# A change to a kernel

A Trainium2 kernel in raw Bass. Each change is traced through the code before it is run; then its result is given, and at the end why.

## The inputs

From the reference program:

~~~python
D_MODEL = 1024
BATCH = 1
SEQ = 256
DEPTH = 2
CONV_CH = D_MODEL // 2
CONV_KERNEL = 31
HEAD_DIM = 64
N_HEADS = (D_MODEL // 2) // HEAD_DIM
ATTN_WIDTH = N_HEADS * HEAD_DIM
MOBA_BLOCK = 256
MOBA_TOPK = 3
Q_CHUNK = 128
NUM_BUCKETS = 32
MAX_DISTANCE = 2048
D_FF = ((int(8 * D_MODEL / 3) + 255) // 256) * 256
FFN_CONV = 3
EPS = 1e-6
IN_WIDTH = 2 * CONV_CH + 3 * ATTN_WIDTH + 2 * D_MODEL
IN_SPLITS = (CONV_CH, 2 * CONV_CH, 2 * CONV_CH + ATTN_WIDTH, 2 * CONV_CH + 2 * ATTN_WIDTH,
             2 * CONV_CH + 3 * ATTN_WIDTH, 2 * CONV_CH + 3 * ATTN_WIDTH + D_MODEL)
kernel_name = "hybrid_conformer_moba_gated_trunk"
_drawn_inputs = setup_inputs
def setup_inputs(seed: int = 0) -> dict:
    key = jax.random.key(seed)
    ks = jax.random.split(key, 24)
    f32 = jnp.float32
    def nrm(k, shape, scale):
        return jax.random.normal(k, shape, f32) * scale
    L, D, C, A, F = DEPTH, D_MODEL, CONV_CH, ATTN_WIDTH, D_FF
    return {
        "x": nrm(ks[0], (BATCH, SEQ, D), 1.0),
        "c": nrm(ks[1], (BATCH, D), 1.0),
        "ada_w": nrm(ks[2], (L, D, 6 * D), 0.5 * D ** -0.5),
        "ada_b": nrm(ks[3], (L, 6 * D), 0.02),
        "norm1_g": 1.0 + nrm(ks[4], (L, D), 0.05),
        "w_in": nrm(ks[5], (L, D, IN_WIDTH), D ** -0.5),
        "conv_w": nrm(ks[6], (L, CONV_KERNEL, C), CONV_KERNEL ** -0.5),
        "conv_b": nrm(ks[7], (L, C), 0.02),
        "conv_ln_g": 1.0 + nrm(ks[8], (L, C), 0.05),
        "conv_ln_b": nrm(ks[9], (L, C), 0.02),
        "q_norm_g": 1.0 + nrm(ks[10], (L, HEAD_DIM), 0.05),
        "k_norm_g": 1.0 + nrm(ks[11], (L, HEAD_DIM), 0.05),
        "w_pa": nrm(ks[12], (L, C, D), C ** -0.5),
        "w_pb": nrm(ks[13], (L, A, D), A ** -0.5),
        "w_o": nrm(ks[14], (L, D, D), D ** -0.5),
        "norm2_g": 1.0 + nrm(ks[15], (L, D), 0.05),
        "w_up": nrm(ks[16], (L, D, 2 * F), D ** -0.5),
        "ffn_conv_w": nrm(ks[17], (L, FFN_CONV, 2 * F), FFN_CONV ** -0.5),
        "ffn_conv_b": nrm(ks[18], (L, 2 * F), 0.02),
        "w_down": nrm(ks[19], (L, F, D), F ** -0.5),
        "rel_bias": nrm(ks[20], (N_HEADS, NUM_BUCKETS), 0.5),
    }
def setup_inputs(seed=0):
    import zlib
    import numpy as np
    out = dict(_drawn_inputs(seed))
    spreads = {}
    factors = {'norm1_g': 5.975,
     'conv_b': 8.0,
     'conv_ln_g': 7.045,
     'conv_ln_b': 8.0,
     'q_norm_g': 8.0,
     'k_norm_g': 8.0,
     'ffn_conv_b': 7.095,
     'rel_bias': 2.958}
    for name, (base, spread) in spreads.items():
        noise = np.random.default_rng([zlib.crc32(name.encode()), seed]).standard_normal(out[name].shape)
        drawn = base * np.exp(spread * noise) if base else spread * noise
        out[name] = __import__('jax').numpy.asarray(drawn.astype(out[name].dtype))
    for name, factor in factors.items():
        out[name] = (out[name] * factor).astype(out[name].dtype)
    return out
~~~

## The kernel

This version passes the check below. Parts that the changes do not touch are left out, as marked.

~~~python
import math
from contextlib import ExitStack
import numpy as np
import concourse.bass as bass
from concourse import mybir
F32 = mybir.dt.float32
F32R = mybir.dt.float32r
BF16 = mybir.dt.bfloat16
ALU = mybir.AluOpType
ACT = mybir.ActivationFunctionType
AX = mybir.AxisListType
P = 128
D = 1024
T = 256
DEPTH = 2
CONV_CH = D // 2
TAPS = 31
HD = 64
HEADS = (D // 2) // HD
BUCKETS = 32
MAX_DISTANCE = 2048
D_FF = ((int(8 * D / 3) + 255) // 256) * 256
FTAPS = 3
EPS = 1e-6
KD = D // P
KC = CONV_CH // P
TT = T // P
PAIRS = D_FF // (2 * P)
KF = 2 * D_FF // P
CH = 2048
MASKED = -1.0e30
QKV = (0, 1, 4, 5, 6, 7)
CONV = (2, 3, 8, 9)
N_GATE = 10
N_PB = 18
N_PA = 20
N_WO = 22
N_FFN = 26
N_SPLIT = N_FFN + 3 * PAIRS
ADA_GROUPS = 6 * D // 512
ADA_FIRST = 4
ADA_LAST = 2
ADA_AFTER = 7
N_ADA = 2 * ADA_GROUPS
RAW_SLOTS = 6
SPLIT_SLOTS = 3
LOOKAHEAD = 2
def ada_group_after(n):
    g = ADA_FIRST + (n - ADA_AFTER) // 2
    if n >= ADA_AFTER and (n - ADA_AFTER) % 2 == 0 and g < ADA_GROUPS - ADA_LAST:
        return g
    return None
def stream_order():
    order = [("ada", a) for a in range(2 * ADA_FIRST)]
    order.insert(-2, ("split", 0))
    for n in range(N_SPLIT):
        if n > 0:
            order.append(("split", n))
        g = ada_group_after(n)
        if g is not None:
            order += [("ada", 2 * g), ("ada", 2 * g + 1)]
        if n == N_FFN - 1:
            order += [("ada", a) for a in range(2 * (ADA_GROUPS - ADA_LAST), 2 * ADA_GROUPS)]
    return order
ORDER = stream_order()
N_RAW = len(ORDER)
RAW_OF = {what: r for r, what in enumerate(ORDER)}
FFN_ROUNDS = (PAIRS - 1) // 2
R_LOOP = RAW_OF[("split", N_FFN + 2)] + RAW_SLOTS
USES = [sum(r % RAW_SLOTS == s for r in range(N_RAW)) for s in range(RAW_SLOTS)]
V_G1 = 0
V_G2 = V_G1 + KD
V_CW = V_G2 + KD
V_CB = V_CW + TAPS * KC
V_LG = V_CB + KC
V_LB = V_LG + KC
V_QG = V_LB + KC
V_KG = V_QG + 1
V_FW = V_KG + 1
V_FB = V_FW + FTAPS * KF
V_AB = V_FB + KF
NV = V_AB + 6 * KD
M_SH1, M_SC1, M_GA1, M_SH2, M_SC2, M_GA2 = (KD * i for i in range(6))
TABLE = 2 * T - P - 1
CONV_OPS = [(tap, t) for half in (0, 2) for tap in range(TAPS) for t in (half, half + 1)]
CONV_FROM = 4
CONV_SHARES = [8, 0, 4, 12, 14, 10, 10, 10, 10, 10, 9, 9, 9, 9]
N_ATTEND = 7
CONV_BANKS = (2, 3, 0, 1)
def conv_share(n):
    at = n - CONV_FROM
    if not 0 <= at < len(CONV_SHARES):
        return []
    return range(sum(CONV_SHARES[:at]), sum(CONV_SHARES[:at + 1]))
assert sum(CONV_SHARES) == len(CONV_OPS)
def trunk(nc, stream, x_in, c_in, packs_in, rel_in, onehot_in, ident_in, out):
    ctx = ExitStack()
    with ctx:
        def sb(name, shape, dt=F32):
            return ctx.enter_context(nc.sbuf_tensor(name, shape, dt))
        def sem(name):
            return ctx.enter_context(nc.semaphore(name))
# ... lines 103 to 108 left out
        work = sb("work", [P, KD, T])
# ... lines 110 to 133 left out
        vec = sb("vec", [P, NV])
        mod = sb("mod", [P, 6 * KD])
        gs = sb("gs", [P, 2, KD])
        qg8 = sb("qg8", [P, 1])
# ... lines 138 to 154 left out
        table_dram = nc.dram_tensor("table_scratch", (HEADS, TABLE), F32, kind="Internal").ap()
        def bias_of(h, cols):
            whole = bias[:, h, :]
            return bass.AP(tensor=whole.tensor, offset=whole.offset + T - 1 - cols.start,
                           ap=[whole.ap[0], [-1, cols.stop - cols.start]])
        bank = [ctx.enter_context(nc.psum_tensor(f"bank{i}", [P, 512], F32)) for i in range(8)]
# ... lines 161 to 167 left out
        mod_done = sem("mod_done")
        vec_done = sem("vec_done")
        gs_done = sem("gs_done")
# ... lines 171 to 236 left out
        def raw_need(L, r, uses_more=0):
            return L * (16 * USES[r % RAW_SLOTS]) + (16 * (r // RAW_SLOTS + 1) + 16 * uses_more)
        def wo_place(j, t):
            if (j, t) == (3, 1):
                return 5, slice(0, T)
            return (2 + j) % 4, slice(t * T, (t + 1) * T)
# ... lines 243 to 245 left out
            def fetch(r_of_all, slot):
                sp.dma_start(raw[slot][:, :], stream[r_of_all, :, :]).then_inc(raw_full[slot], 16)
# ... lines 248 to 294 left out
                def power(i):
                    pool.wait_ge(stat_ev, L * 3 + (i + 1))
                    nc.gpsimd.tensor_tensor(rstd[:, :], stat[:, :], neg_half[:, 0:TT],
                                            ALU.pow).then_inc(rstd_done, 1)
# ... lines 299 to 306 left out
        def _(act):
# ... lines 308 to 313 left out
            with act.Fori(0, DEPTH) as L:
                def split(n, it=0):
                    slot = n % SPLIT_SLOTS
                    r = RAW_OF[("split", n)]
                    act.wait_ge(raw_full[r % RAW_SLOTS], raw_need(L, r, it))
                    if n >= SPLIT_SLOTS:
                        act.wait_ge(used, L * N_SPLIT + it * RAW_SLOTS + (n + 1 - SPLIT_SLOTS))
                    else:
                        act.wait_ge(vec_done, L + 1)
                    nc.scalar.activation(w_hi[slot][:, :], raw[r % RAW_SLOTS][:, :],
                                         ACT.Copy).then_inc(hi_done, 1)
                def rows(g):
                    act.wait_ge(ada_used, L * N_ADA + 2 * (g + 1))
                    if g < ADA_FIRST:
                        dst, src = ada_rows_a[:, g, :], bank[g]
                    elif g < ADA_GROUPS - 1:
                        act.wait_ge(modt, L * ADA_GROUPS + g)
                        dst, src = ada_rows_b[:, :], bank[7]
                    else:
                        dst, src = ada_rows_c, bank[6]
                    nc.scalar.activation(dst, src[:, :], ACT.Copy).then_inc(row_ev, 1)
                def squares(i):
                    for c in range(0, KD, 2):
                        act.wait_ge(x_upd, L * (2 * KD) + (i * KD + c + 2))
                        nc.scalar.activation(work[:, c:c + 2, :], x[:, c:c + 2, :],
                                             ACT.Square).then_inc(sq_x, 1)
                def high_h(i):
                    act.wait_ge(gs_done, L * 3 + (1 if i == 0 else 3))
                    for c in range(KD):
                        act.wait_ge(xn_done, L * 8 + i * 4 + c // 2 + 1)
                        shift = (M_SH1 if i == 0 else M_SH2) + c
                        nc.scalar.activation(h_hi[:, c, :], work[:, c, :], ACT.Identity,
                                             bias=mod[:, shift:shift + 1],
                                             scale=gs[:, i, c:c + 1]).then_inc(hi_h, 1)
                squares(0)
                for g in range(ADA_FIRST - 1):
                    rows(g)
                split(0)
                rows(ADA_FIRST - 1)
                high_h(0)
                split(1)
                def conv_gate(j):
                    act.wait_ge(used, L * N_SPLIT + CONV[2 * j + 1] + 1)
                    if j == 0:
                        act.wait_ge(modt, L * ADA_GROUPS + ADA_FIRST)
                    nc.scalar.activation(gates[:, 2 * j:2 * j + 2, :],
                                         bank[CONV_BANKS[2 * j + 1]][:, :].rearrange("p (a t) -> p a t", a=2),
                                         ACT.Sigmoid).then_inc(cg_sig, 1)
                def qk_squares(m):
                    act.wait_ge(used, L * N_SPLIT + QKV[2 * m + 1] + 1)
                    for tt in range(TT):
                        if m == 1:
                            act.wait_ge(qk_red, L * 2 * TT + tt + 1)
                        nc.scalar.activation(lin[:, 2 * tt:2 * tt + 2, :],
                                             bank[tt][:, :].rearrange("p (a t) -> p a t", a=2),
                                             ACT.Square).then_inc(qk_sq, 1)
                def qk_copy(m):
                    if m == 0:
                        act.wait_ge(gs_done, L * 3 + 2)
                    for b in range(2):
                        act.wait_ge(qk_tr, L * 4 + 2 * m + b + 1)
                        dst = (qT if m == 0 else kT)[:, 2 * b:2 * b + 2, :]
                        gain = qg8[:, 0:1] if m == 0 else vec[:, V_KG:V_KG + 1]
                        nc.scalar.activation(dst, bank[4 + b][:, :].rearrange("p (a t) -> p a t", a=2),
                                             ACT.Copy, scale=gain).then_inc(qk_ev, 1)
                def v_copy():
                    act.wait_ge(used, L * N_SPLIT + QKV[5] + 1)
                    for tt in range(TT):
                        nc.scalar.activation(v_tok[:, tt, :], bank[2 + tt][:, :], ACT.Copy).then_inc(v_ev, 1)
                def gate_copy(j, func):
                    act.wait_ge(used, L * N_SPLIT + N_GATE + j + 1)
                    if j < 2:
                        act.wait_ge(glu_done, L * 2 + 2)
                    nc.scalar.activation(gates[:, 2 * j:2 * j + 2, :],
                                         bank[(2 + j) % 4][:, :].rearrange("p (a t) -> p a t", a=2),
                                         func).then_inc(gate_ev, 1)
                def exponentials(t):
                    act.wait_ge(max_done, L * HEADS + t + 1)
                    nc.scalar.activation(probs[:, t % 2, 0:P], probs[:, t % 2, 0:P], ACT.Exp,
                                         bias=row_max[:, t, 0:1], accum_out=row_sum[:, t, 0:1])
                    nc.scalar.activation(probs[:, t % 2, P:3 * P], probs[:, t % 2, P:3 * P], ACT.Exp,
                                         bias=row_max[:, t, 1:2],
                                         accum_out=row_sum[:, t, 1:2]).then_inc(exp_done, 1)
                def attend(t):
                    act.wait_ge(pt_mm, L * (HEADS + 1) + t)
                    if t >= 2:
                        hh = t - 2
                        act.wait_ge(inv_done, L * HEADS + hh + 1)
                        for tt in range(TT):
                            last = nc.scalar.activation(
                                o_tok[:, tt, hh * HD:(hh + 1) * HD],
                                bank[5][:, 3 * P + tt * HD:3 * P + (tt + 1) * HD],
                                ACT.Copy, scale=row_inv[:, hh, tt:tt + 1])
                    if t <= HEADS:
                        last = nc.scalar.activation(pT[:, (t - 1) % 2, :], bank[5][:, 0:3 * P], ACT.Copy)
                    last.then_inc(pt_ev, 1)
                def ln_squares():
                    act.wait_ge(cen_done, L + 1)
                    nc.scalar.activation(lin[:, :, :], acc[:, :, :], ACT.Square).then_inc(sq_ln, 1)
                def ln_tail():
                    act.wait_ge(cn_done, L + 1)
                    for t in range(KC):
                        nc.scalar.activation(lin[:, t, :], acc[:, t, :], ACT.Sigmoid,
                                             bias=vec[:, V_LB + t:V_LB + t + 1],
                                             scale=vec[:, V_LG + t:V_LG + t + 1]).then_inc(ln_sig, 1)
                    for t in range(KC):
                        act.wait_ge(a_done, L * KC + t + 1)
                        nc.scalar.activation(a_hi[:, t, :], acc[:, t, :], ACT.Copy).then_inc(a_hi_done, 1)
                def gate_sigmoids():
                    for part in (gates[:, 0:KD, :], gates[:, KD:KD + 2, :]):
                        nc.scalar.activation(part, part, ACT.Sigmoid).then_inc(gate_sig, 1)
                def o_high():
                    for b in range(2):
                        act.wait_ge(o_tr, L * 2 + b + 1)
                        nc.scalar.activation(o_hi[:, 2 * b:2 * b + 2, :],
                                             bank[4 + b][:, :].rearrange("p (a t) -> p a t", a=2),
                                             ACT.Copy).then_inc(o_hi_done, 1)
                def m_high(i):
                    act.wait_ge(m_done, L * 4 + i + 1)
                    nc.scalar.activation(h_hi[:, 2 * i:2 * i + 2, :], gates[:, 2 * i:2 * i + 2, :],
                                         ACT.Copy).then_inc(m_hi_done, 1)
                for n in range(N_FFN):
                    turn = n - N_ATTEND
                    if n == 18:
                        ln_squares()
                    if n == N_WO - 1:
                        m_high(2)
                        m_high(3)
                    split(n + LOOKAHEAD)
                    if n == 4:
                        qk_copy(0)
                    if n == 7:
                        qk_copy(1)
                    if n == 16:
# ... lines 448 to 461 left out
                        gate_copy(n - N_GATE, ACT.Copy if n < 15 else ACT.Sigmoid)
                    g = ada_group_after(n)
                    if g is not None:
                        rows(g)
                    if 1 <= turn <= HEADS + 1:
                        attend(turn)
                    if n == N_PA:
                        m_high(0)
                        m_high(1)
                squares(1)
                rows(ADA_GROUPS - 2)
                split(N_FFN + 2)
                rows(ADA_GROUPS - 1)
                high_h(1)
                split(N_FFN + 3)
                def ffn(i, first, parity, opening=False):
                    for s in range(2):
                        act.wait_ge(used, L * N_SPLIT + (first + s + 1))
                        if s == 0 and not opening:
                            act.wait_ge(f_lo_done, L * PAIRS + i)
                        for t in range(2):
                            col = 2 * i + t + s * (KF // 2)
                            b = bank[2 * parity + s]
                            nc.scalar.activation(u[:, 2 * s + t, :], b[:, t * T:(t + 1) * T], ACT.Identity,
                                                 bias=at(V_FB, col), scale=at(V_FW + 2 * KF, col)).then_inc(u_ev, 1)
                    act.wait_ge(u_conv, L * 8 * PAIRS + i * 8 + 8)
                    nc.scalar.activation(u[:, 2:4, :], u[:, 2:4, :], ACT.Silu).then_inc(u_silu, 1)
                    act.wait_ge(f_done, L * PAIRS + i + 2)
                    nc.scalar.activation(f_hi[:, parity, :, :], u[:, 0:2, :], ACT.Copy).then_inc(f_hi_done, 1)
                def at(base, col):
                    if isinstance(col, int):
                        return vec[:, base + col:base + col + 1]
                    return vec[:, bass.ds(col + base, 1)]
# ... lines 495 to 510 left out
        def _(dve):
# ... lines 512 to 520 left out
            with dve.Fori(0, DEPTH) as L:
                def split(n, it=0):
                    slot = n % SPLIT_SLOTS
                    r = RAW_OF[("split", n)]
                    dve.wait_ge(hi_done, L * N_SPLIT + it * RAW_SLOTS + n + 1)
                    nc.vector.tensor_tensor(w_lo[slot][:, :], raw[r % RAW_SLOTS][:, :],
                                            w_hi[slot][:, :].bitcast(F32), ALU.subtract).then_inc(lo_done, 1)
                def mean_square(i, width, b):
                    dve.wait_ge(stat_mm, L * 3 + i + 1)
                    nc.vector.tensor_scalar(stat[:, :], bank[b][:, 256:256 + TT], 1.0 / width, EPS,
                                            ALU.mult, ALU.add).then_inc(stat_ev, 1)
                def diagonal(i):
                    dve.wait_ge(rstd_done, L * 3 + i + 1)
                    for tt in range(TT):
                        last = nc.vector.tensor_scalar(diag[:, tt, :], ident[:, :], rstd[:, tt:tt + 1], None,
                                                       ALU.mult)
                    last.then_inc(diag_done, 1)
                def scale_x(i):
                    dve.wait_ge(bcast, L * 3 + (1 if i == 0 else 3))
                    for c in range(0, KD, 2):
                        nc.vector.tensor_tensor(work[:, c:c + 2, :], x[:, c:c + 2, :],
                                                bank[4][:, 0:T].unsqueeze(1).broadcast_to((P, 2, T)),
                                                ALU.mult).then_inc(xn_done, 1)
                def norm_gain(i):
                    sc = M_SC1 if i == 0 else M_SC2
                    g = V_G1 if i == 0 else V_G2
                    nc.vector.scalar_tensor_tensor(gs[:, i, :], mod[:, sc:sc + KD], 1.0, vec[:, g:g + KD],
                                                   op0=ALU.add, op1=ALU.mult).then_inc(gs_done, 1)
                def low_h(i):
                    shift = M_SH1 if i == 0 else M_SH2
                    for c in range(KD + 1):
                        if c < KD:
                            dve.wait_ge(hi_h, L * 16 + i * 8 + c + 1)
                            nc.vector.tensor_scalar(work[:, c, :], work[:, c, :], gs[:, i, c:c + 1],
                                                    mod[:, shift + c:shift + c + 1],
                                                    ALU.mult, ALU.add).then_inc(aff_h, 1)
                        if c >= 1:
                            dve.wait_ge(aff_h, L * 16 + i * 8 + c)
                            nc.vector.tensor_tensor(h_lo[:, c - 1, :], work[:, c - 1, :],
                                                    h_hi[:, c - 1, :].bitcast(F32),
                                                    ALU.subtract).then_inc(lo_h, 1)
                def mod_columns(g, count, src):
                    dve.wait_ge(modt, L * ADA_GROUPS + g + count)
                    cols = slice(4 * g, 4 * (g + count))
                    ada_b = vec[:, V_AB + cols.start:V_AB + cols.stop]
                    nc.vector.tensor_tensor(mod[:, cols], src, ada_b, ALU.add).then_inc(mod_done, count)
                mean_square(0, D, 4)
                diagonal(0)
                scale_x(0)
                split(0)
                dve.wait_ge(vec_done, L + 1)
                mod_columns(0, ADA_FIRST, bank[6][:, 0:4 * ADA_FIRST])
                dve.wait_ge(mod_done, L * ADA_GROUPS + ADA_FIRST)
                norm_gain(0)
                nc.vector.tensor_scalar(qg8[:, :], vec[:, V_QG:V_QG + 1], HD ** -0.5, None,
                                        ALU.mult).then_inc(gs_done, 1)
                low_h(0)
                split(1)
                def glu_half(j):
                    dve.wait_ge(cg_sig, L * 2 + j + 1)
                    nc.vector.tensor_tensor(glu[:, 2 * j:2 * j + 2, TAPS - 1:],
                                            bank[CONV_BANKS[2 * j]][:, :].rearrange("p (a t) -> p a t", a=2),
                                            gates[:, 2 * j:2 * j + 2, :], ALU.mult).then_inc(glu_done, 1)
                def conv_steps(n):
                    for i in conv_share(n):
# ... lines 586 to 588 left out
                        if tap == 0:
                            dve.wait_ge(glu_done, L * 2 + t // 2 + 1)
                            nc.vector.tensor_scalar(acc[:, t, :], src, w, vec[:, V_CB + t:V_CB + t + 1],
                                                    ALU.mult, ALU.add).then_inc(conv, 1)
                        else:
                            dve.wait_ge(conv, L * len(CONV_OPS) + i - 1)
                            nc.vector.scalar_tensor_tensor(acc[:, t, :], src, w, acc[:, t, :],
                                                           op0=ALU.mult, op1=ALU.add).then_inc(conv, 1)
                def qk_sums(m):
                    for tt in range(TT):
# ... lines 599 to 630 left out
                def inverse(t):
                    dve.wait_ge(exp_done, L * HEADS + t + 1)
                    nc.vector.reciprocal(row_inv[:, t, :], row_sum[:, t, :]).then_inc(inv_done, 1)
                def centre():
                    dve.wait_ge(mean_mm, L + 1)
                    nc.vector.scalar_tensor_tensor(
                        acc[:, :, :], bank[6][:, 0:T].unsqueeze(1).broadcast_to((P, KC, T)),
                        -1.0 / CONV_CH, acc[:, :, :], op0=ALU.mult, op1=ALU.add).then_inc(cen_done, 1)
                def ln_tail():
                    dve.wait_ge(bcast, L * 3 + 2)
                    nc.vector.tensor_tensor(acc[:, :, :], acc[:, :, :],
                                            bank[6][:, 0:T].unsqueeze(1).broadcast_to((P, KC, T)),
                                            ALU.mult).then_inc(cn_done, 1)
# ... lines 644 to 668 left out
                def ready(n, tiles, early):
                    if tiles == 1:
                        dve.wait_ge(bank_mm, L * 8 + early + 1)
                    else:
                        dve.wait_ge(used, L * N_SPLIT + n + 1)
                def merge_a(j):
                    def product(b):
                        i = 2 * j + b
                        ready(N_PA + j, 2 * b + 1, 2 + j)
                        g = gates[:, 2 * i:2 * i + 2, :]
                        nc.vector.tensor_tensor(g, bank[(2 + i) % 4][:, :].rearrange("p (a t) -> p a t", a=2),
                                                g, ALU.mult).then_inc(pa_ev, 1)
                    def total(b):
                        i = 2 * j + b
                        g, other = gates[:, 2 * i:2 * i + 2, :], gates[:, KD + 2 * i:KD + 2 * i + 2, :]
                        dve.wait_ge(pa_ev, L * 4 + i + 1)
                        nc.vector.tensor_tensor(g, g, other, ALU.add).then_inc(m_done, 1)
                    def low(b):
                        i = 2 * j + b
                        dve.wait_ge(m_hi_done, L * 4 + i + 1)
                        nc.vector.tensor_tensor(h_lo[:, 2 * i:2 * i + 2, :], gates[:, 2 * i:2 * i + 2, :],
                                                h_hi[:, 2 * i:2 * i + 2, :].bitcast(F32),
                                                ALU.subtract).then_inc(m_lo_done, 1)
# ... lines 692 to 697 left out
                def o_low():
                    for b in range(2):
                        dve.wait_ge(o_hi_done, L * 2 + b + 1)
                        nc.vector.tensor_tensor(o_lo[:, 2 * b:2 * b + 2, :],
                                                bank[4 + b][:, :].rearrange("p (a t) -> p a t", a=2),
                                                o_hi[:, 2 * b:2 * b + 2, :].bitcast(F32),
                                                ALU.subtract).then_inc(o_lo_done, 1)
                def residual(c, src, gate):
                    nc.vector.scalar_tensor_tensor(x[:, c, :], src, mod[:, gate + c:gate + c + 1], x[:, c, :],
                                                   op0=ALU.mult, op1=ALU.add).then_inc(x_upd, 1)
                for n in range(N_FFN):
# ... lines 709 to 740 left out
                    if N_WO <= n < N_FFN:
                        if n == N_WO:
                            dve.wait_ge(mod_done, L * ADA_GROUPS + ADA_GROUPS - ADA_LAST)
                            norm_gain(1)
                        for t in range(2):
# ... lines 746 to 748 left out
                            else:
                                dve.wait_ge(bank_mm, L * 8 + 5)
                            b, cols = wo_place(n - N_WO, t)
                            residual(c, bank[b][:, cols], M_GA1)
                mean_square(2, D, 4)
                diagonal(2)
                split(N_FFN + 2)
                scale_x(1)
                low_h(1)
                mod_columns(ADA_GROUPS - ADA_LAST, ADA_LAST, bank[5][:, 0:4 * ADA_LAST])
                split(N_FFN + 3)
                def at(base, col):
                    if isinstance(col, int):
                        return vec[:, base + col:base + col + 1]
                    return vec[:, bass.ds(col + base, 1)]
                def ffn(i, parity):
                    done = 0
                    for tap in (1, 0):
                        back = 2 - tap
                        for s in range(2):
                            for t in range(2):
                                if tap == 1:
                                    dve.wait_ge(u_ev, L * 4 * PAIRS + i * 4 + 2 * s + 2)
                                else:
                                    dve.wait_ge(u_conv, L * 8 * PAIRS + i * 8 + done - 3)
                                col = 2 * i + t + s * (KF // 2)
                                dst = u[:, 2 * s + t, back:T]
                                nc.vector.scalar_tensor_tensor(
                                    dst, bank[2 * parity + s][:, t * T:(t + 1) * T - back],
                                    at(V_FW + tap * KF, col), dst,
                                    op0=ALU.mult, op1=ALU.add).then_inc(u_conv, 1)
                                done += 1
                    dve.wait_ge(u_silu, L * PAIRS + i + 1)
                    nc.vector.tensor_tensor(u[:, 0:2, :], u[:, 0:2, :], u[:, 2:4, :], ALU.mult).then_inc(f_done, 1)
                    dve.wait_ge(f_hi_done, L * PAIRS + i + 1)
                    nc.vector.tensor_tensor(f_lo[:, parity, :, :], u[:, 0:2, :],
                                            f_hi[:, parity, :, :].bitcast(F32), ALU.subtract).then_inc(f_lo_done, 1)
                ffn(0, 0)
                def ffn_round(it, last):
                    for j in range(2):
                        base = N_FFN + 2 + 3 * j
                        split(base + 2, it=it)
                        split(base + 3, it=it)
                        if not (last and j == 1):
                            split(base + 4, it=it)
                        ffn(it * 2 + (1 + j), (1 + j) % 2)
# ... lines 795 to 804 left out
        def _(pe):
# ... lines 806 to 811 left out
            with pe.Fori(0, DEPTH) as L:
                def three(dst, lo_slot, hi_slot, cols, a_hi_, a_lo_, first, last, check=True):
                    nc.tensor.matmul(dst, hi_slot[:, cols], a_hi_, start=first, stop=False,
                                     skip_group_check=not check)
                    nc.tensor.matmul(dst, hi_slot[:, cols], a_lo_, start=False, stop=False,
                                     skip_group_check=not check)
                    return nc.tensor.matmul(dst, lo_slot[:, cols], a_hi_, start=False, stop=last,
                                            skip_group_check=not check)
# ... lines 820 to 850 left out
                def wo_last(n):
                    slot = n % SPLIT_SLOTS
                    pe.wait_ge(lo_done, L * N_SPLIT + n + 1 + RAW_SLOTS)
                    for t in range(2):
                        b, cols = wo_place(n - N_WO, t)
                        for k in range(KD):
                            col = k * 2 * P + t * P
                            last = three(bank[b][:, cols], w_lo[slot], w_hi[slot], slice(col, col + P),
                                         h_hi[:, k, :], h_lo[:, k, :], k == 0, k == KD - 1)
                        last.then_inc((bank_mm, used)[t], 1)
                def token_chunk(n, m, half):
                    slot = n % SPLIT_SLOTS
                    pe.wait_ge(lo_done, L * N_SPLIT + n + 1 + RAW_SLOTS)
                    b = (0, 0, 2)[m]
                    for kk in range(4):
                        k = 4 * half + kk
                        if m == 0:
                            pe.wait_ge(lo_h, L * 16 + k + 1)
                        w = slice(kk * 512, (kk + 1) * 512)
                        for tt in range(TT):
                            tok = slice(tt * P, (tt + 1) * P)
                            dst = bank[b + tt][:, :]
                            nc.tensor.matmul(dst, h_hi[:, k, tok], w_hi[slot][:, w], start=(k == 0), stop=False)
                            nc.tensor.matmul(dst, h_lo[:, k, tok], w_hi[slot][:, w], start=False, stop=False)
                            last = nc.tensor.matmul(dst, h_hi[:, k, tok], w_lo[slot][:, w], start=False,
                                                    stop=(k == KD - 1))
                    last.then_inc(used, 1)
                def ada_rows(g, b):
                    for half in range(2):
                        r = RAW_OF[("ada", 2 * g + half)]
                        pe.wait_ge(raw_full[r % RAW_SLOTS], raw_need(L, r))
                        for kk in range(4):
                            last = nc.tensor.matmul(bank[b][32 * kk:32 * kk + 32, :], cond[:, 4 * half + kk, :],
                                                    raw[r % RAW_SLOTS][:, kk * 512:(kk + 1) * 512],
                                                    start=(half == 0), stop=(half == 1))
                        last.then_inc(ada_used, 1)
                def turn_rows(g):
                    pe.wait_ge(row_ev, L * ADA_GROUPS + g + 1)
                    if g < ADA_FIRST:
                        rows, dst = ada_rows_a[:, g, :], bank[6][:, 4 * g:4 * g + 4]
                    elif g < ADA_GROUPS - ADA_LAST:
                        rows, dst = ada_rows_b, bank[7][:, 0:4]
                    else:
                        at = 4 * (g - ADA_GROUPS + ADA_LAST)
                        rows, dst = (ada_rows_b if at == 0 else ada_rows_c), bank[5][:, at:at + 4]
                    for q in range(4):
                        last = nc.tensor.matmul(dst[:, q:q + 1], rows[:, q * P:(q + 1) * P], ones[:, 0:1],
                                                start=True, stop=True)
                    last.then_inc(modt, 1)
                def sum_squares(i, src, tiles, b):
                    for c in range(tiles):
                        if i == 1:
                            pe.wait_ge(sq_ln, L + 1)
                        else:
                            pe.wait_ge(sq_x, L * 8 + (i // 2) * 4 + c // 2 + 1)
                        for tt in range(TT):
                            last = nc.tensor.matmul(bank[b][:, 256 + tt:257 + tt], src[:, c, tt * P:(tt + 1) * P],
                                                    ones[:, 0:1], start=(c == 0 and tt == 0), stop=(c == tiles - 1),
                                                    skip_group_check=True)
                    last.then_inc(stat_mm, 1)
                def spread(i, b):
                    pe.wait_ge(diag_done, L * 3 + i + 1)
                    for tt in range(TT):
                        last = nc.tensor.matmul(bank[b][:, tt * P:(tt + 1) * P], ones[:, :], diag[:, tt, :],
                                                start=True, stop=True)
                    last.then_inc(bcast, 1)
# ... lines 917 to 924 left out
                def attend(t):
                    if t < HEADS:
                        if t >= 1:
                            pe.wait_ge(s_ev, L * HEADS + t)
                        part = slice((t % 2) * HD, (t % 2 + 1) * HD)
                        qh, kh = qT[part, t // 2, :], kT[part, t // 2, :]
                        nc.tensor.matmul(bank[4][:, 0:P], qh[:, 0:P], kh[:, 0:P], start=True, stop=True)
                        nc.tensor.matmul(bank[4][:, P:3 * P], qh[:, P:T], kh[:, :], start=True,
                                         stop=True).then_inc(s_mm, 1)
                    if t >= 1:
                        if t >= 2:
                            pe.wait_ge(pt_ev, L * (HEADS + 1) + t - 1)
                            hh = t - 2
                            p_of = pT[:, hh % 2, :]
                            cols = slice(hh * HD, (hh + 1) * HD)
                            nc.tensor.matmul(bank[5][:, 3 * P:3 * P + HD], p_of[:, 0:P], v_tok[:, 0, cols],
                                             start=True, stop=True)
                            nc.tensor.matmul(bank[5][:, 3 * P + HD:4 * P], p_of[:, P:2 * P], v_tok[:, 0, cols],
                                             start=True, stop=False)
                            last = nc.tensor.matmul(bank[5][:, 3 * P + HD:4 * P], p_of[:, 2 * P:3 * P],
                                                    v_tok[:, 1, cols], start=False, stop=True)
                        if t <= HEADS:
                            pe.wait_ge(exp_done, L * HEADS + t)
                            for i in range(3):
                                last = nc.tensor.transpose(bank[5][:, i * P:(i + 1) * P],
                                                           probs[:, (t - 1) % 2, i * P:(i + 1) * P], ident[:, :])
                        last.then_inc(pt_mm, 1)
                ada_rows(0, 0)
                sum_squares(0, work, KD, 4)
                ada_rows(1, 1)
                ada_rows(2, 2)
                spread(0, 4)
                for g in range(ADA_FIRST - 1):
                    turn_rows(g)
                ada_rows(ADA_FIRST - 1, ADA_FIRST - 1)
                turn_rows(ADA_FIRST - 1)
                for n in range(N_FFN):
                    if n in QKV:
                        m, half = divmod(QKV.index(n), 2)
                        if n == QKV[2]:
                            pe.wait_ge(qk_norm, L * 2 * TT + TT)
                        if n == QKV[4]:
                            pe.wait_ge(glu_done, L * 2 + 1)
                        token_chunk(n, m, half)
                    elif n in CONV:
                        if n == CONV[2]:
                            pe.wait_ge(qk_norm, L * 2 * TT + 2 * TT)
                        chunk(n, [CONV_BANKS[CONV.index(n)]], h_hi, h_lo, KD)
                    elif n < N_PB:
                        j = n - N_GATE
# ... lines 975 to 990 left out
                        def a_ready(k):
                            pe.wait_ge(a_lo_done, L * KC + k + 1)
# ... lines 993 to 1000 left out
                            def m_ready(k):
                                pe.wait_ge(m_lo_done, L * 4 + 1 + k // 2)
# ... lines 1003 to 1030 left out
                        for t in range(KC):
                            last = nc.tensor.matmul(bank[6][:, 0:T], ones[:, :], acc[:, t, :], start=(t == 0),
                                                    stop=(t == KC - 1))
                        last.then_inc(mean_mm, 1)
                    if n == 18:
                        spread(1, 6)
                ada_rows(ADA_GROUPS - 2, 7)
                sum_squares(2, work, KD, 4)
                pe.wait_ge(cn_done, L + 1)
                ada_rows(ADA_GROUPS - 1, 6)
                spread(2, 4)
                turn_rows(ADA_GROUPS - 2)
                turn_rows(ADA_GROUPS - 1)
                def up_ready(k):
                    pe.wait_ge(lo_h, L * 16 + 8 + k + 1)
                def down(n, slot, i, parity, by_bank=False):
                    pe.wait_ge(lo_done, L * N_SPLIT + n + (1 + RAW_SLOTS))
# ... lines 1048 to 1058 left out
                chunk(N_FFN + 1, [1], h_hi, h_lo, KD)
                pe.wait_ge(mod_done, L * ADA_GROUPS + ADA_GROUPS)
                for b in range(4, 8):
                    nc.tensor.matmul(bank[b][:, :], zeros[:, 0:P], zeros[:, :], start=True, stop=True)
# ... lines 1063 to 1081 left out
def _stream(w):
    chunks = []
    def tall(m, rows, cols):
        b = m[rows, cols]
        return b.reshape(b.shape[0] // P, P, b.shape[1]).transpose(1, 0, 2).reshape(P, CH)
    every = slice(None)
    for l in range(DEPTH):
        w_in = w["w_in"][l]
        for kind, n in ORDER:
            if kind == "ada":
                g, half = divmod(n, 2)
                c = tall(w["ada_w"][l], slice(half * 512, half * 512 + 512), slice(g * 512, g * 512 + 512))
            elif n in QKV:
                m, half = divmod(QKV.index(n), 2)
                at = 2 * CONV_CH + m * 512
                c = tall(w_in, slice(half * 512, half * 512 + 512), slice(at, at + 512))
            elif n in CONV:
                j, gate = divmod(CONV.index(n), 2)
# ... lines 1100 to 1127 left out
def _packs(w):
    out = np.empty((P, DEPTH, NV), np.float32)
    def put(l, at, v):
        cols = v.reshape(-1, P).T
        out[:, l, at:at + cols.shape[1]] = cols
    for l in range(DEPTH):
# ... lines 1134 to 1137 left out
        put(l, V_LG, w["conv_ln_g"][l])
        put(l, V_LB, w["conv_ln_b"][l])
        put(l, V_QG, np.concatenate([w["q_norm_g"][l]] * 2))
        put(l, V_KG, np.concatenate([w["k_norm_g"][l]] * 2))
        put(l, V_FW, w["ffn_conv_w"][l])
        put(l, V_FB, w["ffn_conv_b"][l])
        put(l, V_AB, w["ada_b"][l])
    return out
def _onehot():
    hot = np.zeros((BUCKETS + 1, TABLE), np.float32)
    exact = BUCKETS // 2
    for i in range(TABLE):
        dist = i - (P - 1)
        if dist < 0:
            b = BUCKETS
        elif dist < exact:
            b = dist
        else:
            b = min(exact + int(math.log(dist / exact) / math.log(MAX_DISTANCE / exact) * (BUCKETS - exact)),
                    BUCKETS - 1)
        hot[b, i] = 1.0
    return hot
def kernel(**inputs):
# ... lines 1161 to 1173 left out
    args = [nc.dram_tensor(f"in_{n}", a.shape, F32, kind="ExternalInput").ap() for n, a in arrays.items()]
    out = nc.dram_tensor("out_x", (P, KD, T), F32, kind="ExternalOutput").ap()
# ... lines 1176 to 1180 left out
~~~

## The check

Each version is built for the chip and then run in the instruction-level simulator with its race detector on. The run must end, and the outputs must be finite and agree with the reference within bounds. A version can fail by a data race, a semaphore race, a deadlock, NaN or inf, wrong values, a read of memory that it has not written, or a refusal by the build. The simulator fills memory that was never written with NaN and refuses most reads of bytes that still belong to an earlier tile.

## Change 1, to the kernel above

~~~diff
--- before.py
+++ after.py
@@ -42,6 +42,7 @@
 ADA_LAST = 2
 ADA_AFTER = 7
 N_ADA = 2 * ADA_GROUPS
+ADA_COLUMNS = (0, 2, 1, 3) + tuple(range(ADA_FIRST, ADA_GROUPS))
 RAW_SLOTS = 6
 SPLIT_SLOTS = 3
 LOOKAHEAD = 2
@@ -52,7 +53,7 @@
     return None
 def stream_order():
     order = [("ada", a) for a in range(2 * ADA_FIRST)]
-    order.insert(-2, ("split", 0))
+    order.insert(ADA_FIRST, ("split", 0))
     for n in range(N_SPLIT):
         if n > 0:
             order.append(("split", n))
@@ -80,7 +81,9 @@
 V_FB = V_FW + FTAPS * KF
 V_AB = V_FB + KF
 NV = V_AB + 6 * KD
-M_SH1, M_SC1, M_GA1, M_SH2, M_SC2, M_GA2 = (KD * i for i in range(6))
+M_GA1, M_SH2, M_SC2, M_GA2 = (KD * i for i in range(2, 6))
+def m_shift(i, c):
+    return M_SH2 + c if i else c // 4 * 8 + c % 4
 TABLE = 2 * T - P - 1
 CONV_OPS = [(tap, t) for half in (0, 2) for tap in range(TAPS) for t in (half, half + 1)]
 CONV_FROM = 4
@@ -318,8 +321,6 @@
                     act.wait_ge(raw_full[r % RAW_SLOTS], raw_need(L, r, it))
                     if n >= SPLIT_SLOTS:
                         act.wait_ge(used, L * N_SPLIT + it * RAW_SLOTS + (n + 1 - SPLIT_SLOTS))
-                    else:
-                        act.wait_ge(vec_done, L + 1)
                     nc.scalar.activation(w_hi[slot][:, :], raw[r % RAW_SLOTS][:, :],
                                          ACT.Copy).then_inc(hi_done, 1)
                 def rows(g):
@@ -337,20 +338,21 @@
                         act.wait_ge(x_upd, L * (2 * KD) + (i * KD + c + 2))
                         nc.scalar.activation(work[:, c:c + 2, :], x[:, c:c + 2, :],
                                              ACT.Square).then_inc(sq_x, 1)
-                def high_h(i):
-                    act.wait_ge(gs_done, L * 3 + (1 if i == 0 else 3))
-                    for c in range(KD):
+                def high_h(i, half):
+                    act.wait_ge(gs_done, L * 4 + (2 + half if i == 0 else 4))
+                    for c in range(4 * half, 4 * half + 4):
                         act.wait_ge(xn_done, L * 8 + i * 4 + c // 2 + 1)
-                        shift = (M_SH1 if i == 0 else M_SH2) + c
+                        shift = m_shift(i, c)
                         nc.scalar.activation(h_hi[:, c, :], work[:, c, :], ACT.Identity,
                                              bias=mod[:, shift:shift + 1],
                                              scale=gs[:, i, c:c + 1]).then_inc(hi_h, 1)
                 squares(0)
-                for g in range(ADA_FIRST - 1):
+                split(0)
+                for g in range(ADA_FIRST):
                     rows(g)
-                split(0)
-                rows(ADA_FIRST - 1)
-                high_h(0)
+                    if g == 1:
+                        high_h(0, 0)
+                high_h(0, 1)
                 split(1)
                 def conv_gate(j):
                     act.wait_ge(used, L * N_SPLIT + CONV[2 * j + 1] + 1)
@@ -369,7 +371,7 @@
                                              ACT.Square).then_inc(qk_sq, 1)
                 def qk_copy(m):
                     if m == 0:
-                        act.wait_ge(gs_done, L * 3 + 2)
+                        act.wait_ge(gs_done, L * 4 + 1)
                     for b in range(2):
                         act.wait_ge(qk_tr, L * 4 + 2 * m + b + 1)
                         dst = (qT if m == 0 else kT)[:, 2 * b:2 * b + 2, :]
@@ -436,9 +438,6 @@
                     turn = n - N_ATTEND
                     if n == 18:
                         ln_squares()
-                    if n == N_WO - 1:
-                        m_high(2)
-                        m_high(3)
                     split(n + LOOKAHEAD)
                     if n == 4:
                         qk_copy(0)
@@ -465,14 +464,15 @@
                         rows(g)
                     if 1 <= turn <= HEADS + 1:
                         attend(turn)
-                    if n == N_PA:
-                        m_high(0)
-                        m_high(1)
+                    if N_PA <= n < N_WO:
+                        m_high(2 * (n - N_PA))
+                        m_high(2 * (n - N_PA) + 1)
                 squares(1)
                 rows(ADA_GROUPS - 2)
+                rows(ADA_GROUPS - 1)
+                high_h(1, 0)
+                high_h(1, 1)
                 split(N_FFN + 2)
-                rows(ADA_GROUPS - 1)
-                high_h(1)
                 split(N_FFN + 3)
                 def ffn(i, first, parity, opening=False):
                     for s in range(2):
@@ -541,20 +541,23 @@
                         nc.vector.tensor_tensor(work[:, c:c + 2, :], x[:, c:c + 2, :],
                                                 bank[4][:, 0:T].unsqueeze(1).broadcast_to((P, 2, T)),
                                                 ALU.mult).then_inc(xn_done, 1)
-                def norm_gain(i):
-                    sc = M_SC1 if i == 0 else M_SC2
-                    g = V_G1 if i == 0 else V_G2
-                    nc.vector.scalar_tensor_tensor(gs[:, i, :], mod[:, sc:sc + KD], 1.0, vec[:, g:g + KD],
+                def norm_gain(i, half=None):
+                    if i == 0:
+                        sc, dst = mod[:, 8 * half + 4:8 * half + 8], slice(4 * half, 4 * half + 4)
+                    else:
+                        sc, dst = mod[:, M_SC2:M_SC2 + KD], slice(0, KD)
+                    g = vec[:, (V_G2 if i else V_G1) + dst.start:(V_G2 if i else V_G1) + dst.stop]
+                    nc.vector.scalar_tensor_tensor(gs[:, i, dst], sc, 1.0, g,
                                                    op0=ALU.add, op1=ALU.mult).then_inc(gs_done, 1)
-                def low_h(i):
-                    shift = M_SH1 if i == 0 else M_SH2
-                    for c in range(KD + 1):
-                        if c < KD:
+                def low_h(i, half):
+                    for c in range(4 * half, 4 * half + 5):
+                        if c < 4 * half + 4:
+                            shift = m_shift(i, c)
                             dve.wait_ge(hi_h, L * 16 + i * 8 + c + 1)
                             nc.vector.tensor_scalar(work[:, c, :], work[:, c, :], gs[:, i, c:c + 1],
-                                                    mod[:, shift + c:shift + c + 1],
+                                                    mod[:, shift:shift + 1],
                                                     ALU.mult, ALU.add).then_inc(aff_h, 1)
-                        if c >= 1:
+                        if c > 4 * half:
                             dve.wait_ge(aff_h, L * 16 + i * 8 + c)
                             nc.vector.tensor_tensor(h_lo[:, c - 1, :], work[:, c - 1, :],
                                                     h_hi[:, c - 1, :].bitcast(F32),
@@ -566,15 +569,16 @@
                     nc.vector.tensor_tensor(mod[:, cols], src, ada_b, ALU.add).then_inc(mod_done, count)
                 mean_square(0, D, 4)
                 diagonal(0)
+                split(0)
                 scale_x(0)
-                split(0)
                 dve.wait_ge(vec_done, L + 1)
-                mod_columns(0, ADA_FIRST, bank[6][:, 0:4 * ADA_FIRST])
-                dve.wait_ge(mod_done, L * ADA_GROUPS + ADA_FIRST)
-                norm_gain(0)
                 nc.vector.tensor_scalar(qg8[:, :], vec[:, V_QG:V_QG + 1], HD ** -0.5, None,
                                         ALU.mult).then_inc(gs_done, 1)
-                low_h(0)
+                for half in range(2):
+                    mod_columns(2 * half, 2, bank[6][:, 8 * half:8 * half + 8])
+                    dve.wait_ge(mod_done, L * ADA_GROUPS + 2 * half + 2)
+                    norm_gain(0, half)
+                    low_h(0, half)
                 split(1)
                 def glu_half(j):
                     dve.wait_ge(cg_sig, L * 2 + j + 1)
@@ -752,9 +756,10 @@
                             residual(c, bank[b][:, cols], M_GA1)
                 mean_square(2, D, 4)
                 diagonal(2)
+                scale_x(1)
+                low_h(1, 0)
+                low_h(1, 1)
                 split(N_FFN + 2)
-                scale_x(1)
-                low_h(1)
                 mod_columns(ADA_GROUPS - ADA_LAST, ADA_LAST, bank[5][:, 0:4 * ADA_LAST])
                 split(N_FFN + 3)
                 def at(base, col):
@@ -858,12 +863,14 @@
                             last = three(bank[b][:, cols], w_lo[slot], w_hi[slot], slice(col, col + P),
                                          h_hi[:, k, :], h_lo[:, k, :], k == 0, k == KD - 1)
                         last.then_inc((bank_mm, used)[t], 1)
-                def token_chunk(n, m, half):
+                def token_chunk(n, m, half, between=None):
                     slot = n % SPLIT_SLOTS
                     pe.wait_ge(lo_done, L * N_SPLIT + n + 1 + RAW_SLOTS)
                     b = (0, 0, 2)[m]
                     for kk in range(4):
                         k = 4 * half + kk
+                        if kk == 2 and between:
+                            between()
                         if m == 0:
                             pe.wait_ge(lo_h, L * 16 + k + 1)
                         w = slice(kk * 512, (kk + 1) * 512)
@@ -949,15 +956,15 @@
                                 last = nc.tensor.transpose(bank[5][:, i * P:(i + 1) * P],
                                                            probs[:, (t - 1) % 2, i * P:(i + 1) * P], ident[:, :])
                         last.then_inc(pt_mm, 1)
+                sum_squares(0, work, KD, 4)
                 ada_rows(0, 0)
-                sum_squares(0, work, KD, 4)
+                spread(0, 4)
                 ada_rows(1, 1)
+                turn_rows(0)
+                turn_rows(1)
                 ada_rows(2, 2)
-                spread(0, 4)
-                for g in range(ADA_FIRST - 1):
-                    turn_rows(g)
-                ada_rows(ADA_FIRST - 1, ADA_FIRST - 1)
-                turn_rows(ADA_FIRST - 1)
+                ada_rows(3, 3)
+                turn_rows(2)
                 for n in range(N_FFN):
                     if n in QKV:
                         m, half = divmod(QKV.index(n), 2)
@@ -965,7 +972,7 @@
                             pe.wait_ge(qk_norm, L * 2 * TT + TT)
                         if n == QKV[4]:
                             pe.wait_ge(glu_done, L * 2 + 1)
-                        token_chunk(n, m, half)
+                        token_chunk(n, m, half, between=(lambda: turn_rows(3)) if n == 0 else None)
                     elif n in CONV:
                         if n == CONV[2]:
                             pe.wait_ge(qk_norm, L * 2 * TT + 2 * TT)
@@ -1034,11 +1041,11 @@
                         last.then_inc(mean_mm, 1)
                     if n == 18:
                         spread(1, 6)
+                sum_squares(2, work, KD, 4)
                 ada_rows(ADA_GROUPS - 2, 7)
-                sum_squares(2, work, KD, 4)
+                spread(2, 4)
                 pe.wait_ge(cn_done, L + 1)
                 ada_rows(ADA_GROUPS - 1, 6)
-                spread(2, 4)
                 turn_rows(ADA_GROUPS - 2)
                 turn_rows(ADA_GROUPS - 1)
                 def up_ready(k):
@@ -1090,7 +1097,8 @@
         for kind, n in ORDER:
             if kind == "ada":
                 g, half = divmod(n, 2)
-                c = tall(w["ada_w"][l], slice(half * 512, half * 512 + 512), slice(g * 512, g * 512 + 512))
+                at = ADA_COLUMNS[g] * 512
+                c = tall(w["ada_w"][l], slice(half * 512, half * 512 + 512), slice(at, at + 512))
             elif n in QKV:
                 m, half = divmod(QKV.index(n), 2)
                 at = 2 * CONV_CH + m * 512
@@ -1141,7 +1149,8 @@
         put(l, V_KG, np.concatenate([w["k_norm_g"][l]] * 2))
         put(l, V_FW, w["ffn_conv_w"][l])
         put(l, V_FB, w["ffn_conv_b"][l])
-        put(l, V_AB, w["ada_b"][l])
+        for g, cols in enumerate(ADA_COLUMNS):
+            put(l, V_AB + 4 * g, w["ada_b"][l][cols * 512:cols * 512 + 512])
     return out
 def _onehot():
     hot = np.zeros((BUCKETS + 1, TABLE), np.float32)
~~~

### Trace

1. Hunks, in order.
- `ADA_COLUMNS` is new: (0,2,1,3,4..11).
- `stream_order` inserts split 0 at index 4.
- `M_SH1` and `M_SC1` give way to `m_shift`.
- ACT `split` loses the `vec_done` wait.
- `high_h` is halved, with `gs_done` now counted four per layer. The opening order is `split(0)`, then rows 0 and 1, `high_h(0,0)`, rows 2 and 3, `high_h(0,1)`.
- `qk_copy` waits `L * 4 + 1`.
- `m_high(2)` and `m_high(3)` move behind `split(23)`.
- ACT tail: `rows(11)` and `high_h(1, ...)` come before `split(28)`.
- DVE: `norm_gain` and `low_h` are halved, `split(0)` precedes `scale_x(0)`, qg8 comes first, and `mod_columns` runs in twos. In the tail, `split(28)` follows `low_h`.
- PE: `token_chunk` takes `between`. `sum_squares`, `spread` and `turn_rows` are reordered in bank 4 and bank 6.
- Host: the ada weight chunks and biases are permuted.

2. Stream. The old order was ada0-5, split0, ada6, ada7. The new one is r0-3 = ada0-3, r4 = split0, r5 = ada4, r6 = ada5 (slot 0), r7 = ada6, r8 = ada7, r9 = split1, r10 = split2 (slot 4). `RAW_OF` and `USES` derive from the list, and N_RAW stays 59 + 24 = 83. Refill r6 needs ada0 used, and r10 needs split 0 subtracted. The release waits of the loader are left out, so nothing is claimed about them. The printed consumers take ada0..7 in order.

3. Host layout. Group 0 is block 0 (shift c0-3) at mod 0:4. Group 1 is block 2 (scale c0-3) at 4:8. Group 2 is block 1 (shift c4-7) at 8:12, and group 3 is block 3 at 12:16. `c // 4 * 8 + c % 4` gives 0..3 and 8..11. Scale is read from `8 * half + 4`, that is 4:8 and 12:16. The biases go to `V_AB + 4 * g` four columns at a time, in the same permutation. M_GA1 = 16, M_SH2 = 24, M_SC2 = 32 and M_GA2 = 40 are unchanged. The values agree.

4. Removed `vec_done` wait. Does it guard `w_hi[0]` in layer 1, last read by PE for n = 57? `squares(0)` now stands in front of `split(0)` and waits `x_upd` up to 16 + 8 = 24. That is every residual of layer 0, and the last eight of those read finished down banks. Slots 1 and 2 are covered by the same wait. Are ACT's reads of `vec` still ordered? `high_h` waits `gs_done`, which DVE raises only after `dve.wait_ge(vec_done, L + 1)`, and every printed ACT read of `vec` comes later. Both uses of the wait are replaced.

5. Opening, L = 0, engine by engine.
- ACT squares raise `sq_x`, and PE `sum_squares` raises `stat_mm`.
- DVE raises `stat_ev`, pool raises `rstd_done`, and DVE `diagonal` raises `diag_done`.
- PE does `ada_rows(0,0)`, then `spread(0,4)`, which gives bcast 1.
- DVE `split(0)` needs hi_done 1, and ACT `split(0)` needs only raw r4, which waits on nobody late.
- PE does `ada_rows(1,1)`. `turn_rows(0)` and `turn_rows(1)` need row_ev 1 and 2, from ACT rows 0 and 1 at ada_used 2 and 4. modt becomes 2.
- DVE qg8 makes gs_done 1, `mod_columns(0,2)` needs modt 2, mod_done becomes 2, and `norm_gain(0,0)` makes gs_done 2.
- ACT `high_h(0,0)` needs 2 and gives hi_h 1..4. DVE `low_h(0,0)` gives lo_h 1..4.
- PE finishes ada rows 2 and 3 with ada_used 8. ACT rows 2 and 3 give row_ev 3 and 4. `turn_rows(2)` makes modt 3.

6. Is there a cycle through `turn_rows(3)`? DVE half 1 waits modt 4, and `turn_rows(3)` runs inside chunk 0 at kk == 2. Before it PE needs lo_done 7 (split 0, with the offset of 6 the passing waits carry) and lo_h 1 and 2, the last two supplied by half 0. It then needs row_ev 4, which ACT issues before `high_h(0,1)`. modt 4 releases mod_columns(2,2), gs_done 3, hi_h 5..8 and lo_h 5..8. kk = 2 and 3 need lo_h 3 and 4. Chunk 1 needs 5..8 and split 1, which follow on ACT and DVE. No cycle appears.

7. Bank 6 collision. DVE reads `bank[6][:, 0:8]` after modt 2 while PE will later write columns 8:12. The PSUM page of the Trainium skill says disjoint columns of one bank and quadrant still collide, so columns alone do not help. Is `turn_rows(2)` ordered behind the read? It waits row_ev 3. ACT `rows(2)` comes after `high_h(0, 0)`, which waits gs_done 2. DVE reaches that increment only after `dve.wait_ge(mod_done, ... + 2)`, so the read has completed. `turn_rows(3)` is later still, and the second DVE read waits modt 4 with both writes finished.

8. Banks 0 to 3. Chunk 0 starts banks 0 and 1, and ACT's reads of them completed at row_ev 1 and 2, which PE has waited for. Banks 2 and 3 are first rewritten by conv chunks after row_ev 4 inside chunk 0. The accumulation groups open in banks 0 and 1 are not in bank 6, so its `start=True` clears none of their bits. Bank 4: `spread(0,4)` follows stat_ev through the rstd and diag chain, so `mean_square` has read the bank. In layer 1 `sum_squares` into bank 4 waits for x_upd 18 through sq_x. Residual columns 0 and 1 are covered, as before the edit, but the bank assignment of the down residuals is unseen.

9. `low_h` loops. Half 0 has c = 0..4: affine 0..3, subtract 0..3 with aff_h 1..4. Half 1 has c = 4..8: affine 4..7, subtract 4..7 with aff_h 5..8. For i = 1, L = 1 the base is 24, which matches eight increments per call pair. DVE's own read of `gs` is covered because hi_h implies ACT saw gs_done.

10. `gs_done` per layer: qg8, two halves, `norm_gain(1)`, four in all. The waits are 1, 2, 3, 4 plus 4L, all raised by DVE in order. `norm_gain(1)` with half None reads `mod[:, M_SC2:...]` and dst 0:8, so all shapes are [128, 8]. The half forms are [128, 4].

11. `m_high` move. ACT `split(23)` waits used 21, meaning chunk 20, and does not need m_hi_done. The raw slot was ada19's, used by then. `m_high(2)` and `m_high(3)` follow in the same iteration. DVE's order of merge and split is left out. An ACT split placed earlier adds no wait on DVE's `merge_a`, if, as the printed lines suggest, PE chunk 20 needs only a_lo data and split 20.

12. Tail. PE does `sum_squares(2)`, ada rows into bank 7, spread, the cn_done wait, ada rows into bank 6, then the turns. ACT `rows(10)` needs ada_used 22 and modt 10. `rows(11)` needs 24, which lies behind spread(2) and diag_done 3, and that follows from squares(1) alone. `split(28)` refills ada20's slot, consumed by then. Bank 5 columns 0:4 written by `turn_rows(10)` follow residual(7)'s read through x_upd, `squares(1)` and row_ev 11. `rows(11)` skips the used 26 wait of split 28, but squares(1) had x_upd for all wo residuals, whose last wait implies it. `ada_rows_c` is declared out of sight. The copy moves over one split only.

13. Names: no printed line still uses `M_SH1` or `M_SC1`. The lambda calls `turn_rows`, defined before the loop. `at` in `_stream` is reassigned in the other branches printed.

14. Weighing. No fault was found. The riskiest new access is DVE's early read of bank 6 beside PE's later columns, closed by `act.wait_ge(gs_done, L * 4 + (2 + half if i == 0 else 4))` ahead of `rows(2)`. The residual risk sits in the unseen loader. The forecast is a pass.

Verdict before the run: it passes the check (chance of passing: 86 in 100).

### Result

The version passed the check.

## Why change 1 passed

A near version deadlocked:

~~~text
DeadlockException: Deadlock detected!
simulate(): machine quiescent with 7 timeline(s) still parked — deadlock:
  Core 0: DVE waits for ACT, ACT waits for DVE.
  The program has branches, so an instruction said to be still to come may never run.
  Core 0: DVE is stuck at I-1706 (TensorScalarPtr, kernel.py:557): hi_h (Sem123) is 4 and must be >= 5. ACT I-852 (Activation, kernel.py:346) adds 1 on each pass of its loop, and ACT is stuck in that loop at I-873; 15 more instructions would add to it.
[cut]
~~~

From that version to this one:

~~~diff
--- before.py
+++ after.py
@@ -340,5 +340,5 @@
                                              ACT.Square).then_inc(sq_x, 1)
                 def high_h(i, half):
-                    act.wait_ge(gs_done, L * 4 + (1 + 2 * half if i == 0 else 4))
+                    act.wait_ge(gs_done, L * 4 + (2 + half if i == 0 else 4))
                     for c in range(4 * half, 4 * half + 4):
                         act.wait_ge(xn_done, L * 8 + i * 4 + c // 2 + 1)
@@ -372,5 +372,5 @@
                 def qk_copy(m):
                     if m == 0:
-                        act.wait_ge(gs_done, L * 4 + 2)
+                        act.wait_ge(gs_done, L * 4 + 1)
                     for b in range(2):
                         act.wait_ge(qk_tr, L * 4 + 2 * m + b + 1)
@@ -573,5 +573,6 @@
                 scale_x(0)
                 dve.wait_ge(vec_done, L + 1)
-                nc.vector.tensor_scalar(qg8[:, :], vec[:, V_QG:V_QG + 1], HD ** -0.5, None, ALU.mult)
+                nc.vector.tensor_scalar(qg8[:, :], vec[:, V_QG:V_QG + 1], HD ** -0.5, None,
+                                        ALU.mult).then_inc(gs_done, 1)
                 for half in range(2):
                     mod_columns(2 * half, 2, bank[6][:, 8 * half:8 * half + 8])
~~~

The halved opening rests on a new count of `gs_done`: one for `qg8`, one for each half of `norm_gain(0, half)`, one for `norm_gain(1)`. That is four per layer, which matches `L * 4`, and before `high_h(0, 1)` exactly three exist. That call waits `2 + half` = 3, so it passes.

The near version left `qg8` without `.then_inc(gs_done, 1)` but asked for `1 + 2 * half`. Half 0 waited for 1 and passed, giving `hi_h` 4. Half 1 waited for 3, while DVE had raised only 2. The fourth source, `norm_gain(1)`, lies far behind `low_h(0, 1)`. DVE therefore stood at the affine of c = 4, which needs `hi_h` 5. This is the message's "is 4 and must be >= 5". ACT's I-873 is likely the `gs_done` wait; the part of the message shown does not name its semaphore. The rule is plain counting from the code.

The same wait also keeps bank 6 safe. `high_h(0, 0)` needs `gs_done` 2, which DVE raises after its read of columns 0:8 has completed. ACT reaches `rows(2)` only afterwards, and `turn_rows(2)` waits for that copy's `row_ev`. The PSUM page makes a same-bank, same-quadrant overlap a collision even at disjoint columns.

The trace in hindsight. The forecast was right. Steps 5, 6 and 10 decided it: they count `gs_done` as 1, 2, 3, 4 per layer and find every waited value raised before it is needed, which is the count the near version broke. Step 7 closes the bank 6 overlap with the correct chain.

Step 11's claim that PE chunk 20 "needs only a_lo data and split 20" rests partly on left-out lines, as does step 13 on the branches of `_stream`. Step 2 left the loader's release waits open and step 8 the banks of the down residuals; the pass settles both for the simulated run. It settles nothing about the chip.

To carry over. When a stage is split into halves and a semaphore gains increments, list every increment of it in program order and check that each wait's value is reached before the producer itself blocks on that waiter, and that the total per loop trip equals the multiplier of `L`.
